# Gate and up projections: sign-flipped Winograd factors, with two of the weight sums formed by accumulating DMA

A Trainium2 kernel in Tile, reviewed for correctness before it was run.

## The reference

~~~python
import math
import jax, jax.numpy as jnp
from jax import lax
import numpy as np
D_MODEL = 2048
BATCH = 1
SEQ = 512
DEPTH = 1
CHUNK = 64
Q_BLOCK = 128
EPS = 1e-6
ROPE_THETA = 10000.0
M_HEADS = 4
M_DV = D_MODEL // 2 // M_HEADS
M_DQK = M_DV // 2
M_CONV = 4
GATE_CAP = 15.0
M_WIDTH = M_HEADS * M_DV
A_HEADS = 8
A_DH = D_MODEL // 2 // A_HEADS // 2
A_DV = 2 * A_DH
A_WIDTH = A_HEADS * A_DV
D_FF = -(-8 * D_MODEL // (3 * 256)) * 256
N_MQK = M_HEADS * M_DQK
IN_SIZES = (N_MQK, N_MQK, M_WIDTH, M_WIDTH, M_HEADS, M_HEADS,
            2 * A_HEADS * A_DH, 2 * A_HEADS * A_DH, A_WIDTH)
N_IN = sum(IN_SIZES)
kernel_name = "hybrid_mlstm_diffattn_block"
def rmsnorm(x, g):
    x32 = x.astype(jnp.float32)
    y = x32 * lax.rsqrt(jnp.mean(x32 * x32, axis=-1, keepdims=True) + EPS)
    return (y * g.astype(jnp.float32)).astype(x.dtype)
def split_proj(p):
    idx = np.cumsum(np.array(IN_SIZES))[:-1].tolist()
    return jnp.split(p, idx, axis=-1)
def rope(t, pos):
    half = t.shape[-1] // 2
    inv = ROPE_THETA ** (-jnp.arange(half, dtype=jnp.float32) / half)
    ang = pos.astype(jnp.float32)[:, None] * inv[None, :]
    cos = jnp.cos(ang).astype(t.dtype)
    sin = jnp.sin(ang).astype(t.dtype)
    t1, t2 = t[..., :half], t[..., half:]
    return jnp.concatenate([t1 * cos - t2 * sin, t2 * cos + t1 * sin], axis=-1)
def causal_conv(x, w, b):
    K = w.shape[0]
    S = x.shape[1]
    xp = jnp.pad(x, ((0, 0), (K - 1, 0), (0, 0)))
    y = b
    for j in range(K):
        y = y + xp[:, j:j + S] * w[j]
    return y
def mlstm_chunkwise(q, k, v, i_pre, f_pre):
    B, H, S, Dqk = q.shape
    Dv = v.shape[-1]
    NC = S // CHUNK
    q = q.astype(jnp.float32) * (Dqk ** -0.5)
    k = k.astype(jnp.float32)
    v = v.astype(jnp.float32)
    logf = jax.nn.log_sigmoid(f_pre.astype(jnp.float32))
    logi = i_pre.astype(jnp.float32)
    def to_chunks(t):
        return jnp.moveaxis(t.reshape((B, H, NC, CHUNK) + t.shape[3:]), 2, 0)
    qc, kc, vc, ic, fc = map(to_chunks, (q, k, v, logi, logf))
    causal = jnp.tril(jnp.ones((CHUNK, CHUNK), dtype=bool))
    def step(carry, xs):
        C, n, m = carry
        qb, kb, vb, ib, fb = xs
        b = jnp.cumsum(fb, axis=-1)
        logD = jnp.where(causal, b[..., :, None] - b[..., None, :] + ib[..., None, :], -jnp.inf)
        inter = b + m[..., None]
        m_t = jnp.maximum(inter, jnp.max(logD, axis=-1))
        Dw = jnp.exp(logD - m_t[..., None])
        inter_w = jnp.exp(inter - m_t)
        s = jnp.einsum('bhtd,bhsd->bhts', qb, kb) * Dw
        num = inter_w[..., None] * jnp.einsum('bhtd,bhde->bhte', qb, C) \
            + jnp.einsum('bhts,bhse->bhte', s, vb)
        den = inter_w * jnp.einsum('bhtd,bhd->bht', qb, n) + jnp.sum(s, axis=-1)
        h = num / jnp.maximum(jnp.abs(den), jnp.exp(-m_t))[..., None]
        bL = b[..., -1]
        w_log = bL[..., None] - b + ib
        m_new = jnp.maximum(bL + m, jnp.max(w_log, axis=-1))
        decay = jnp.exp(bL + m - m_new)
        kw = kb * jnp.exp(w_log - m_new[..., None])[..., None]
        C_new = decay[..., None, None] * C + jnp.einsum('bhsd,bhse->bhde', kw, vb)
        n_new = decay[..., None] * n + jnp.sum(kw, axis=2)
        return (C_new, n_new, m_new), h
    init = (jnp.zeros((B, H, Dqk, Dv), jnp.float32),
            jnp.zeros((B, H, Dqk), jnp.float32),
            jnp.zeros((B, H), jnp.float32))
    _, hc = lax.scan(step, init, (qc, kc, vc, ic, fc))
    return jnp.moveaxis(hc, 0, 2).reshape(B, H, S, Dv)
def diff_attention(q, k, v, lam):
    B, H, _, S, Dh = q.shape
    NB = S // Q_BLOCK
    scale = Dh ** -0.5
    key_chunk = jnp.arange(S) // CHUNK
    qb = jnp.moveaxis(q.reshape(B, H, 2, NB, Q_BLOCK, Dh), 3, 0)
    v32 = v.astype(jnp.float32)
    def block(args):
        qblk, start = args
        s = jnp.einsum('bhcqd,bhckd->bhcqk', qblk, k,
                       preferred_element_type=jnp.float32) * scale
        q_chunk = (start + jnp.arange(Q_BLOCK)) // CHUNK
        mask = key_chunk[None, :] <= q_chunk[:, None]
        p = jax.nn.softmax(jnp.where(mask, s, -jnp.inf), axis=-1)
        a = p[:, :, 0] - lam * p[:, :, 1]
        return jnp.einsum('bhqk,bhkv->bhqv', a, v32)
    out = lax.map(block, (qb, jnp.arange(NB) * Q_BLOCK))
    return jnp.moveaxis(out, 0, 2).reshape(B, H, S, v.shape[-1])
def setup_inputs(seed: int = 0) -> dict:
    key = jax.random.key(seed)
    ks = jax.random.split(key, 20)
    f32 = jnp.float32
    def nrm(k, shape, s):
        return s * jax.random.normal(k, shape, f32)
    return {
        "x": nrm(ks[0], (BATCH, SEQ, D_MODEL), 1.0),
        "norm1_g": 1.0 + nrm(ks[1], (DEPTH, D_MODEL), 0.02),
        "w_in": nrm(ks[2], (DEPTH, D_MODEL, N_IN), D_MODEL ** -0.5),
        "conv_w": nrm(ks[3], (DEPTH, M_CONV, 2 * N_MQK), M_CONV ** -0.5),
        "conv_b": nrm(ks[4], (DEPTH, 2 * N_MQK), 0.02),
        "b_igate": nrm(ks[5], (DEPTH, M_HEADS), 0.1),
        "b_fgate": jnp.linspace(3.0, 6.0, M_HEADS, dtype=f32)[None, :] + nrm(ks[6], (DEPTH, M_HEADS), 0.1),
        "mnorm_g": 1.0 + nrm(ks[7], (DEPTH, M_HEADS, M_DV), 0.02),
        "lambda_q1": nrm(ks[8], (DEPTH, A_DH), 0.1),
        "lambda_k1": nrm(ks[9], (DEPTH, A_DH), 0.1),
        "lambda_q2": nrm(ks[10], (DEPTH, A_DH), 0.1),
        "lambda_k2": nrm(ks[11], (DEPTH, A_DH), 0.1),
        "subln_g": 1.0 + nrm(ks[12], (DEPTH, A_DV), 0.02),
        "w_out": nrm(ks[13], (DEPTH, M_WIDTH + A_WIDTH, D_MODEL), (M_WIDTH + A_WIDTH) ** -0.5),
        "norm2_g": 1.0 + nrm(ks[14], (DEPTH, D_MODEL), 0.02),
        "w_gate": nrm(ks[15], (DEPTH, D_MODEL, D_FF), D_MODEL ** -0.5),
        "w_up": nrm(ks[16], (DEPTH, D_MODEL, D_FF), D_MODEL ** -0.5),
        "w_down": nrm(ks[17], (DEPTH, D_FF, D_MODEL), D_FF ** -0.5),
        "final_g": 1.0 + nrm(ks[18], (D_MODEL,), 0.02),
    }
def reference(x, norm1_g, w_in, conv_w, conv_b, b_igate, b_fgate, mnorm_g,
              lambda_q1, lambda_k1, lambda_q2, lambda_k2, subln_g, w_out,
              norm2_g, w_gate, w_up, w_down, final_g):
    B, S, _ = x.shape
    pos = jnp.arange(S)
    for l in range(DEPTH):
        h = rmsnorm(x, norm1_g[l])
        proj = h @ w_in[l]
        mq, mk, mv, mo, mi, mf, aq, ak, av = split_proj(proj)
        qk = jax.nn.silu(causal_conv(jnp.concatenate([mq, mk], axis=-1), conv_w[l], conv_b[l]))
        mq, mk = qk[..., :N_MQK], qk[..., N_MQK:]
        mq = mq.reshape(B, S, M_HEADS, M_DQK).transpose(0, 2, 1, 3)
        mk = mk.reshape(B, S, M_HEADS, M_DQK).transpose(0, 2, 1, 3)
        mv_h = mv.reshape(B, S, M_HEADS, M_DV).transpose(0, 2, 1, 3)
        i_pre = GATE_CAP * jnp.tanh((mi + b_igate[l]).astype(jnp.float32) / GATE_CAP)
        f_pre = GATE_CAP * jnp.tanh((mf + b_fgate[l]).astype(jnp.float32) / GATE_CAP)
        hm = mlstm_chunkwise(mq, mk, mv_h, i_pre.transpose(0, 2, 1), f_pre.transpose(0, 2, 1))
        hm = rmsnorm(hm, mnorm_g[l][:, None, :]).astype(x.dtype)
        hm = hm.transpose(0, 2, 1, 3).reshape(B, S, M_WIDTH) * jax.nn.sigmoid(mo)
        aq_h = rope(aq.reshape(B, S, A_HEADS, 2, A_DH).transpose(0, 2, 3, 1, 4), pos)
        ak_h = rope(ak.reshape(B, S, A_HEADS, 2, A_DH).transpose(0, 2, 3, 1, 4), pos)
        av_h = av.reshape(B, S, A_HEADS, A_DV).transpose(0, 2, 1, 3)
        lam_init = 0.8 - 0.6 * math.exp(-0.3 * l)
        lam = (jnp.exp(jnp.sum(lambda_q1[l].astype(jnp.float32) * lambda_k1[l].astype(jnp.float32)))
               - jnp.exp(jnp.sum(lambda_q2[l].astype(jnp.float32) * lambda_k2[l].astype(jnp.float32)))
               + lam_init)
        ha = diff_attention(aq_h, ak_h, av_h, lam)
        ha = rmsnorm(ha, subln_g[l]) * (1.0 - lam_init)
        ha = ha.transpose(0, 2, 1, 3).reshape(B, S, A_WIDTH).astype(x.dtype)
        x = x + jnp.concatenate([hm, ha], axis=-1) @ w_out[l]
        h2 = rmsnorm(x, norm2_g[l])
        x = x + (jax.nn.silu(h2 @ w_gate[l]) * (h2 @ w_up[l])) @ w_down[l]
    return rmsnorm(x, final_g)
_drawn_inputs = setup_inputs
def setup_inputs(seed=0):
    import zlib
    import numpy as np
    out = dict(_drawn_inputs(seed))
    spreads = {}
    factors = {'conv_b': 8.0,
     'b_igate': 64.0,
     'mnorm_g': 89.601,
     'lambda_k1': 8.0,
     'lambda_q2': 8.0,
     'subln_g': 65.441,
     'norm2_g': 12.471,
     'final_g': 22.878}
    for name, (base, spread) in spreads.items():
        noise = np.random.default_rng([zlib.crc32(name.encode()), seed]).standard_normal(out[name].shape)
        drawn = base * np.exp(spread * noise) if base else spread * noise
        out[name] = __import__('jax').numpy.asarray(drawn.astype(out[name].dtype))
    for name, factor in factors.items():
        out[name] = (out[name] * factor).astype(out[name].dtype)
    return out
~~~

## The kernel before

This version passed the check below.

Parts that the change does not touch are left out, as marked.

~~~python
import math
from contextlib import ExitStack
from functools import partial
from itertools import chain
import concourse.bass as bass
import concourse.tile as tile
from concourse import mybir
F32 = mybir.dt.float32
F32R = mybir.dt.float32r
AF = mybir.ActivationFunctionType
ALU = mybir.AluOpType
AX = mybir.AxisListType
S = 512
D = 2048
KT = D // 128
NFB = 5632 // 256
NWARM = 9
NSP = 4
CHUNKS = [4, 2]
EPS = 1e-6
CAP = 15.0
LAM_INIT = 0.8 - 0.6 * math.exp(0.0)
PACK = [("g2", 16), ("mg", 8), ("sg", 1), ("cw", 32), ("cb", 8), ("bg", 8),
        ("lam", 256), ("ident", 128), ("tri", 128), ("ones", 128)]
PACK_N = sum(n for _, n in PACK)
def build(nc, tc, ctx, a, out):
    def pool(name, bufs, **kw):
        return ctx.enter_context(tc.tile_pool(name=name, bufs=bufs, **kw))
# ... lines 29 to 32 left out
    PS = bass.MemoryType.PSUM
    def banks_of(*pools):
        st = ExitStack()
        return st, [st.enter_context(tc.tile_pool(name=n, bufs=b, space=PS, reuse_waits="tile")) for n, b in pools]
    psum = list(banks_of(("acc", 4), ("aux", 4)))
    dram = pool("dr", 1, space=bass.MemoryType.DRAM)
    def stage(*pools):
        st = ExitStack()
        return st, [st.enter_context(tc.tile_pool(name=n, bufs=b, reuse_waits="tile")) for n, b in pools]
# ... lines 42 to 46 left out
    def tA():
        return pa.tile([128, 512], F32R, tag="A", name=nm("A"))
    def tS(dt=F32):
        return pS.tile([128, 516], dt, tag="S", name=nm("S"))
    def tT(dt=F32):
        return pT.tile([128, 512], dt, tag="T", name=nm("T"))
    def tacc():
        return psum[1][0].tile([128, 512], F32, tag="acc", name=nm("acc"))
    def taux():
        return psum[1][1].tile([128, 512], F32, tag="aux", name=nm("aux"))
    def tc_(n, p=128, name="c"):
        return cp.tile([p, n], F32, tag=nm("t" + name), name=nm(name))
    def tsm(n, p=128, tag="sm"):
        return pc.tile([p, n], F32, tag=tag, name=nm(tag), bufs=1 if n > 64 else 6 if n == 1 else 2)
    junk = tc_(512, name="junk")
    V, SC, G, PE = nc.vector, nc.scalar, nc.gpsimd, nc.tensor
# ... lines 63 to 74 left out
    def split(hi, lo, src, scale=None):
        if scale is None:
            SC.copy(hi, src)
            V.tensor_tensor(lo, src, hi.bitcast(F32), ALU.subtract)
        else:
            SC.activation(hi, src, AF.Copy, scale=scale)
            V.scalar_tensor_tensor(lo, src, scale, hi.bitcast(F32), ALU.mult, ALU.subtract)
    seq, issued, used, limit = [], [], [0], [0]
    LA = 2
    def issue():
        src, n = seq[len(issued)]
        raw = pW.tile([128, 1024], F32, tag="raw", name=nm("raw"), bufs=7)
        hi = pW.tile([128, 1024], F32R, tag="whi", name=nm("whi"))
        lo = pW.tile([128, 1024], F32R, tag="wlo", name=nm("wlo"))
        parts = 1 if issued else 2
        m = n // parts
        for p in range(parts):
            cs = slice(p * m, p * m + m)
            nc.sync.dma_start(raw[:, cs], src[:, cs])
            split(hi[:, cs], lo[:, cs], raw[:, cs])
            if not issued and p == 0:
                load_x((1,))
        issued.append((hi, lo))
# ... lines 98 to 109 left out
    def slot():
        now[0] += 1
        if queue:
            f = queue[0]
            f[2] += f[1]
            while f[2] >= 1.0 - 1e-9:
                f[2] -= 1.0
                if next(f[0], StopIteration) is StopIteration:
                    queue.pop(0)
                    break
# ... lines 120 to 128 left out
    def proj_tok(ng, n, xh, xl, evac, at=None):
        accs = [tacc() for _ in range(4)]
        for g in range(ng):
            if at is not None:
                at(g)
            wh, wl = granule()
            for tt in range(4):
# ... lines 136 to 143 left out
                slot()
    def proj_feat(xh, xl, banks, done):
        for g in range(4):
            wh, wl = granule()
            for f in range(2):
                for j in range(4):
                    k = 4 * g + j
                    cs = slice(j * 256 + f * 128, j * 256 + f * 128 + 128)
                    first, last = k == 0, k == 15
                    PE.matmul(banks[f], wh[:, cs], xh[k], start=first, stop=False)
                    PE.matmul(banks[f], wh[:, cs], xl[k], start=False, stop=False)
                    PE.matmul(banks[f], wl[:, cs], xh[k], start=False, stop=last)
                    if j % 2 == 1:
                        if last:
# ... lines 158 to 198 left out
    def scalars():
# ... lines 200 to 205 left out
        SC.activation(le, ls, AF.Exp)
        V.tensor_tensor(neglam, le[:, 1:2], le[:, 0:1], ALU.subtract)
        V.tensor_scalar(neglam, neglam, -LAM_INIT, None, ALU.add)
        V.tensor_scalar(sg8, c["sg"], 1.0 - LAM_INIT, None, ALU.mult)
# ... lines 210 to 234 left out
    C = (slice(0, 64), slice(64, 128))
    def queries(acc):
        r = rope(acc)
        res = []
        for i in range(2):
            t = tS(F32R)[:, :512]
            SC.copy(t[C[i], :], r[C[i], :])
            V.tensor_tensor(t[C[1 - i], :], r[C[i], :], t[C[i], :].bitcast(F32), ALU.subtract)
            res.append(t)
        return res
    def keys(acc):
        r = rope(acc)
        his, los = [], []
        for i in range(2):
            t, l = tS(F32R)[:, :512], tS(F32R)[:, :512]
            SC.copy(t[C[i], :], r[C[i], :])
            G.tensor_copy(t[C[1 - i], :], t[C[i], :])
            V.tensor_tensor(l[C[i], :], r[C[i], :], t[C[i], :].bitcast(F32), ALU.subtract)
            G.tensor_copy(l[C[1 - i], :], l[C[i], :])
            his.append(t)
# ... lines 255 to 399 left out
    for h in range(8):
        banks = [tacc(), tacc()]
        qk = []
        proj_feat(xh, xl, banks, lambda f: qk.append((queries, keys)[f](banks[f])))
        heads.append((now[0], qk))
    mvh = [[None, None] for _ in range(4)]
    mvl = [[None, None] for _ in range(4)]
    gsb = tc_(32, name="gsb")
    def mv_tiles(tt, pr):
        if mvh[tt][pr] is None:
            for m, x in ((mvh, 1.0), (mvl, 0.0)):
                m[tt][pr] = tS(F32R)[:, :516].rearrange("p (a d) -> p a d", a=2)
# ... lines 412 to 430 left out
    def gates():
# ... lines 432 to 438 left out
        cr = tsm(16, tag="gc")
        V.scalar_tensor_tensor(cr, u1, -1.0, e, ALU.add, ALU.subtract)
        ru = tsm(16, tag="gr")
        V.reciprocal(ru, u1)
        V.tensor_tensor(cr, cr, ru, ALU.mult)
        lf = tsm(16, tag="glf")
        SC.activation(lf, u1, AF.Ln)
        V.tensor_tensor(lf, cr, lf, ALU.subtract)
        yield
        ps = taux()
        PE.matmul(ps[:, 0:16], tri, lf, start=True, stop=True)
        PE.matmul(ps[:, 16:32], ones, lf, start=True, stop=True)
        F = tc_(32, name="F")
# ... lines 452 to 454 left out
        V.scalar_tensor_tensor(u.rearrange("p (t g) -> p t g", g=4), thv[:, :, 0:4], CAP,
                               F[:, 0:16].rearrange("p (t g) -> p t g", g=4), ALU.mult, ALU.subtract)
        yield
        ps = taux()
# ... lines 459 to 461 left out
        M = tsm(128, p=16, tag="Mr")
# ... lines 463 to 480 left out
        md = dram.tile([16, 128], F32, name="md")
# ... lines 482 to 523 left out
    def mlstm(h, q, k):
# ... lines 525 to 527 left out
        mbv = mb.rearrange("p (i t) -> p i t", i=4)
        nc.sync.dma_start(mbv, src)
        mmv = mm.rearrange("p (i t) -> p i t", i=4)
        G.affine_select(mmv, mbv, pattern=[[0, 4], [1, 128]], compare_op=ALU.is_ge, fill=1e30, base=0,
                        channel_multiplier=-1)
        for _ in range(6):
            yield
        n = [tS(), tS()]
        for p in range(2):
            P = {}
            for j2 in range(p + 1):
                s = taux()
                for J in (2 * j2, 2 * j2 + 1):
                    ks = slice(J * 128, J * 128 + 128)
                    qr = slice(p * 256, p * 256 + 256)
                    three(s[:, J % 2 * 256:J % 2 * 256 + 256], k[0][:, ks], k[1][:, ks], q[0][:, qr], q[1][:, qr],
                          True, True)
                d, hi, lo = tT(), tT(F32R), tT(F32R)
                for J in (2 * j2, 2 * j2 + 1):
                    for I in (2 * p, 2 * p + 1):
                        if I >= J:
                            b = (J * 4 + I) * 4 + h
                            o = J % 2 * 256 + I % 2 * 128
                            SC.activation(d[:, o:o + 128], (mmv if I == J else mbv)[:, I, :], AF.Exp,
                                          scale=-1.0, bias=gt["bias"][:, b:b + 1])
                            P[J, I] = hi[:, o:o + 128], lo[:, o:o + 128]
                for cs in (slice(0, 512),) if j2 < p else (slice(0, 256), slice(384, 512)):
                    V.scalar_tensor_tensor(d[:, cs], s[:, cs], qs, d[:, cs], ALU.mult, ALU.mult)
                    split(hi[:, cs], lo[:, cs], d[:, cs])
                yield
            yield
            for I in (2 * p, 2 * p + 1):
                ps = taux()
                for J in range(I + 1):
                    three(ps[:, 0:258], *P[J, I], mvh[J][h // 2][:, h % 2, :], mvl[J][h // 2][:, h % 2, :],
                          J == 0, J == I)
                i = I * 4 + h
                dn = tsm(1, tag="dn")
                V.tensor_copy(dn, ps[:, 256:257])
                V.scalar_tensor_tensor(dn, dn, -1.0, dn, ALU.mult, ALU.max)
                V.tensor_tensor(rr[:, i:i + 1], dn, gt["clamp"][:, i:i + 1], ALU.max)
                SC.activation(junk[:, :256], ps[:, 0:256], AF.Square, accum_out=mss[:, i:i + 1])
                SC.copy(n[I // 2][:, (I % 2) * 256:(I % 2) * 256 + 256], ps[:, 0:256])
                yield
        num.append(n)
    for h in range(4):
        banks = [tacc(), tacc()]
        qk = []
        proj_feat(xh, xl, banks, lambda f: qk.append(conv(banks[f], 2 * h + f)))
        drain()
        fill(mlstm(h, *qk), 15, 15.5 if h < 3 else 24)
    msc = tc_(16, name="msc")
    def mnorm():
        V.reciprocal(rr, rr)
        var = tsm(16, tag="var16")
        V.tensor_tensor(var, mss, rr, ALU.mult)
        V.tensor_tensor(var, var, rr, ALU.mult)
        V.tensor_scalar(var, var, 1.0 / 256, EPS, ALU.mult, ALU.add)
        rsqrt(msc, var, 16)
        V.tensor_tensor(msc, msc, rr, ALU.mult)
        V.tensor_scalar(msc, msc, 0.5, None, ALU.mult)
    hmT = []
    def mo_proj(ch):
        hm = []
        def evac(tt, acc):
            t = tS()
            SC.activation(t[:, :512], acc, AF.Tanh, scale=hrstd[:, tt:tt + 1])
            for hh in range(2):
                h = 2 * ch + hh
                cs = slice(hh * 256, hh * 256 + 256)
                V.tensor_scalar(t[:, cs], t[:, cs], 1.0, msc[:, tt * 4 + h:tt * 4 + h + 1], ALU.add, ALU.mult)
                V.tensor_tensor(t[:, cs], t[:, cs], num[h][tt // 2][:, (tt % 2) * 256:(tt % 2) * 256 + 256], ALU.mult)
            hm.append(t)
        def at(g):
            if ch == 0 and g == 6:
                drain()
                mnorm()
        proj_tok(8, 512, xh, xl, evac, at)
        return hm
    def hm_split(ch, hm):
        for j in range(4):
            ps = taux()
            for tt in range(4):
                PE.transpose(ps[:, tt * 128:tt * 128 + 128], hm[tt][:, j * 128:j * 128 + 128], ident)
            hi, lo = tA(), tA()
            split(hi, lo, ps, scale=c["mg"][:, ch * 4 + j:ch * 4 + j + 1])
            hmT.append((hi, lo))
            yield
    hm0 = mo_proj(0)
    def ha_split():
        for hf in haf:
            hi, lo = tA(), tA()
            split(hi, lo, hf[:, :512])
            haT.append((hi, lo))
            yield
    fill(chain(hm_split(0, hm0), ha_split()), 12, 28)
    hm1 = mo_proj(1)
    drain()
    fill(hm_split(1, hm1), 4, 14)
    x1d = dram.tile([4, 4, 128, 512], F32, name="x1d")
    ss2 = tc_(16, name="ss2")
    late = []
    h2 = [{} for _ in range(4)]
    class Rows:
        def __init__(self, i):
            self.i = i
        def __getitem__(self, k):
            return (haT + hmT)[k][self.i]
    def tX(dt=F32):
        return late[1].tile([128, 512], dt, tag="x", name=nm("x"), bufs=12)
    def tH(n):
        if n < 2:
            return late[2].tile([128, 512], F32R, tag="h", name=nm("h"), bufs=28)
        return tA()
    def h2_sums(n, xs, ms):
        v = xs.rearrange("p (m j t c) -> p m j t c", m=2, j=2, t=2)
        X = lambda j, t: v[:, ms, j - 1, t - 1, :]
        def put(name, src):
            if name not in h2[n]:
                h2[n][name] = tH(n), tH(n)
            hi, lo = (t.rearrange("p (m c) -> p m c", m=2)[:, ms] for t in h2[n][name])
            split(hi, lo, src)
        def tmp():
            return tX().rearrange("p (m c) -> p m c", m=2)[:, ms]
        put("X11", X(1, 1))
        T1, T2 = tmp(), tmp()
        V.tensor_tensor(T1, X(1, 2), X(1, 1), ALU.subtract)
        V.tensor_tensor(T2, X(2, 2), T1, ALU.subtract)
        put("T2", T2)
        yield
        V.tensor_tensor(X(1, 2), X(2, 2), X(1, 2), ALU.subtract)
        put("T3", X(1, 2))
        put("T1", T1)
        put("X21", X(2, 1))
        yield
        V.tensor_tensor(X(2, 1), X(2, 1), T2, ALU.subtract)
        put("T4", X(2, 1))
        put("X22", X(2, 2))
        yield
    def h2_turn(n, xs, x1, j):
        ps = taux()
        for tt in range(4):
            PE.transpose(ps[:, tt * 128:tt * 128 + 128], x1[tt][:, j * 128:j * 128 + 128], ident)
        SC.activation(xs[:, j * 512:j * 512 + 512], ps, AF.Copy, scale=c["g2"][:, n * 4 + j:n * 4 + j + 1])
    def tXS():
        return late[3].tile([128, 2048], F32, tag="xs", name=nm("xs"), bufs=1)
    def h2_split(n, x1):
        xs = tXS()
        for j in range(4):
            h2_turn(n, xs, x1, j)
            yield
        yield from h2_sums(n, xs, slice(0, 2))
    def open_late():
        drain()
        early.close()
        st, pools = stage(("lx", 1), ("lh", 1), ("ls", 1))
        late.extend([st] + pools)
    for n in range(4):
        x1 = []
        def load_x1():
            for tt in range(4):
                t = tX()
                x1.append(t)
                V.tensor_copy(t[:, 0:1], msc[:, 0:1])
                nc.sync.dma_start(t, a["x"][tt * 128:tt * 128 + 128, n * 512:n * 512 + 512])
        def at(g):
            if g == 4:
                if n == 0:
                    open_late()
                load_x1()
        def evac(tt, acc):
            t = x1[tt]
            V.tensor_tensor(t, acc, t, ALU.add)
            SC.activation(junk, t, AF.Square, accum_out=ss2[:, tt * 4 + n:tt * 4 + n + 1])
            G.dma_start(x1d[tt, n], t)
        proj_tok(8, 512, Rows(0), Rows(1), evac, at)
        drain()
        if n < 3:
            fill(h2_split(n, x1), 7, 16)
    def col_stats(dst, ss):
        var = tsm(4, tag="var")
        V.tensor_reduce(var, ss.rearrange("p (a b) -> p a b", a=4), AX.X, ALU.add)
        V.tensor_scalar(var, var, 1.0 / D, EPS, ALU.mult, ALU.add)
        rsqrt(dst, var, 4)
    rstd2 = tc_(4, name="rstd2")
    bc2 = bc1
    actd = dram.tile([2, NFB, 2, 128, 512], F32, name="actd")
    actv = dram.tile([2, 7, 2 * NSP, 128, 512], F32, name="actv")
    LAP = 2
    ORDER = ["P1", "P6", "P7", "P5", "P2", "P4", "P3"]
    RIGHT = {"P1": "X11", "P6": "T2", "P7": "T3", "P5": "T1", "P2": "X21", "P4": "T4", "P3": "X22"}
    def tW(tag, dt=F32, bufs=3):
        return pW.tile([128, 1024], dt, tag=tag, name=nm(tag), bufs=bufs)
    DOWN = ["P1", "P5", "P3", "P7", "P2", "P6", "P4"]
    more = []
    def tR():
        return more[1].tile([128, 1024], F32, tag="raw2", name=nm("raw2"), bufs=7)
    def left_factors():
        def loads(w, g):
            r = []
            for q in range(4):
                t = tW("raw", bufs=7)
                nc.sync.dma_start(t, a[w][g, q])
                r.append(t)
            return r
        def parts(src):
            hi, lo = tW("whi", F32R), tW("wlo", F32R)
            split(hi, lo, src)
            return hi, lo
        todo = [(w, g) for g in range(NFB) for w in ("w_g", "w_u")]
        nxt = loads(*todo[0])
        for i in range(len(todo)):
            w11, w12, w21, w22 = nxt
            yield parts(w11)
            s1 = tW("raw", bufs=7)
            V.tensor_tensor(s1, w21, w22, ALU.add)
            V.tensor_tensor(w21, w11, w21, ALU.subtract)
            V.tensor_tensor(w11, s1, w11, ALU.subtract)
            yield parts(w11)
            yield parts(w21)
            yield parts(s1)
            if i + 1 < len(todo):
                nxt = loads(*todo[i + 1])
            yield parts(w12)
            yield parts(w22)
            V.tensor_tensor(w12, w12, w11, ALU.subtract)
            yield parts(w12)
        def load(u, i, h):
            j, n = ((0, 0), (0, 1), (1, 1), (1, 0))[i]
            t = tR() if (h if u else i > 1) else tW("raw", bufs=7)
            nc.sync.dma_start(t, a["w_ds"][u // 2, u % 2, j, n, h])
            return t
        order = [(u, i, h) for u in range(2 * NSP) for i in range(4) for h in range(2)]
        got = {}
        pos = [0]
        def upto(k):
            while pos[0] < min(k, len(order)):
                got[order[pos[0]]] = load(*order[pos[0]])
                pos[0] += 1
        upto(4)
        for u in range(2 * NSP):
            for pi, name in enumerate(DOWN):
                if u or pi:
                    upto(8 * u + (8, 8, 8, 10, 10, 12, 14)[pi])
                for h in range(2):
                    B11, B12, B22, B21 = (got.get((u, i, h)) for i in range(4))
                    t, o = {"P1": (B11, None), "P5": (B11, B12), "P3": (B22, None), "P7": (B12, B22),
                            "P2": (B21, None), "P6": (B11, B22), "P4": (B21, B11)}[name]
                    if o is not None:
                        V.tensor_tensor(t, t, o, ALU.add)
                    yield parts(t)
    gen = left_factors()
    ahead = []
    def factor(lap=LAP):
        while len(ahead) <= lap:
            ahead.append(next(gen, None))
        return ahead.pop(0)
    def product(bank, w, name, ms=range(8)):
        for m in ms:
            cs = slice(m * 128, m * 128 + 128)
            xs = slice(m % 2 * 256, m % 2 * 256 + 256)
            hi, lo = (t[:, xs] for t in h2[m // 2][name])
            PE.matmul(bank, w[0][:, cs], hi, start=m == 0, stop=False)
            PE.matmul(bank, w[0][:, cs], lo, start=False, stop=False)
            PE.matmul(bank, w[1][:, cs], hi, start=False, stop=m == 7)
    def stats2():
        col_stats(rstd2, ss2)
        yield
        row_broadcast(bc2, rstd2)
        yield
    st2 = stats2()
    L, R = slice(0, 256), slice(256, 512)
    cur_v = {}
    more_a, nAA = [], [0]
    def tAA():
        nAA[0] += 1
        if (nAA[0] - 1) % 38 < 32:
            return tA()
        return more_a[0].tile([128, 512], F32R, tag="aa", name=nm("aa"))
    def variant(ci, name, into):
        v = ["P1", "P7", "P2", "P4", "P5", "P6", "P3"].index(name)
        into[name] = []
        for h in range(2):
            into[name].append((tAA(), tAA()))
            for p in range(2):
                nc.sync.dma_start(into[name][h][p].bitcast(F32), actv[p, v, 2 * ci + h])
    later = []
    def group(scale, done, first=False, last=False):
        banks = {}
        ps, u, C1, C2 = (tX() for _ in range(4))
        def bank(name):
            if name not in banks:
                banks[name] = (tacc, taux)[len(banks) % 2]()[:, L]
            return banks[name]
        def add(out_, name, other):
            V.tensor_tensor(out_, banks[name], other, ALU.add)
        def after(name):
            if later and name in ("P1", "P6", "P7", "P2"):
                later.pop(0)()
            if name == "P1":
                SC.copy(ps[:, L], banks[name])
            if name == "P6":
                add(u[:, L], name, ps[:, L])
            if name == "P7":
                add(u[:, R], name, u[:, L])
            if name == "P5":
                add(C2[:, R], name, u[:, R])
                add(ps[:, R], name, u[:, L])
            if name == "P2":
                add(C1[:, L], name, ps[:, L])
            if name == "P4":
                add(C2[:, L], name, u[:, R])
                done(1, C2)
            if name == "P3":
                add(C1[:, R], name, ps[:, R])
                done(0, C1)
        order = list(ORDER)
        if first:
            xs = tXS()
            ws = {}
            for i, name in enumerate(order[:3]):
                ws[name] = factor(0)
                product(bank(name), ws[name], name_of(name), range(6))
                if i < 2:
                    for j in (2 * i, 2 * i + 1):
                        h2_turn(3, xs, x1, j)
                    for _ in h2_sums(3, xs, slice(i, i + 1)):
                        pass
            for name in order[:3]:
                product(bank(name), ws[name], name_of(name), range(6, 8))
                after(name)
            order = order[3:]
            next(st2)
        for name in order:
            w = factor()
            product(bank(name), w, name_of(name))
            if first and name == "P2":
                next(st2)
            after(name)
            if last:
                i = {"P1": 0, "P6": 1, "P5": 2, "P4": 3}.get(name)
                if i is not None:
                    variant(0, DOWN[i], cur_v)
    def name_of(p):
        return RIGHT[p]
    for g in range(NFB):
        sl = [None, None]
        def gate(i, t):
            V.tensor_tensor(t, t, bc2, ALU.mult)
            SC.activation(t, t, AF.Silu)
            sl[i] = t
        def up(i, t):
            V.tensor_tensor(t, t, sl[i], ALU.mult)
            def halves(t):
                hi, lo = tX(F32R)[:, :t.shape[1]], t.bitcast(F32R)
                split(hi, lo, t)
                return hi, lo
            if g >= 4 * NSP:
                def keep(t, g=g, i=i):
                    for p, r in enumerate(halves(t)):
                        G.dma_start(actd[p, g, i], r.bitcast(F32))
                later.append(partial(keep, t))
                return
            sl[i] = t
            if i == 1:
                return
            C1, C2 = sl
            Sa, Sb = tX(), tX()
            V.tensor_tensor(Sa[:, L], C1[:, R], C2[:, R], ALU.subtract)
            V.tensor_tensor(Sa[:, R], Sa[:, L], C1[:, L], ALU.subtract)
            V.tensor_tensor(Sb[:, L], C2[:, L], Sa[:, R], ALU.add)
            V.tensor_tensor(C1[:, R], C1[:, L], C1[:, R], ALU.subtract)
            cs = slice(g % 2 * 256, g % 2 * 256 + 256)
            def keep(k, t, g=g, cs=cs):
                for p, r in enumerate(halves(t)):
                    r = r.bitcast(F32)
                    if k == 6:
                        G.dma_start(actv[p, 6, g // 2, :, cs], r)
                    else:
                        G.dma_start(actv[p, k:k + 2, g // 2, :, cs].rearrange("v p c -> p v c"),
                                    r.rearrange("p (v c) -> p v c", v=2))
            later.extend(partial(keep, k, t) for k, t in ((0, C1), (2, C2), (4, Sa), (6, Sb[:, L])))
        group(None, gate, first=g == 0)
        group(None, up, last=g == NFB - 1)
    for f in later:
        f()
    late[0].close()
    mst, (pM, pAA) = stage(("mm", 1), ("aa", 6))
    more_a.append(pAA)
    more.extend(stage(("rr", 1)))
    more[1:] = more[1]
    class Gated:
        def __init__(self, b0, nb):
            self.b0, self.nb, self.got = b0, nb, []
        def more(self, new):
            if len(self.got) < 2 * self.nb:
                b = self.b0 + len(self.got) // 2
                for i in range(2):
                    self.got.append((new(), new()))
                    for p in range(2):
                        nc.sync.dma_start(self.got[-1][p].bitcast(F32), actd[p, b, i])
    M = [{}, {}]
    psum[0].close()
    pst, (pP1,) = banks_of(("p1", 2))
    psum[:] = banks_of(("pair", 2))
    chunks = [Gated(4 * NSP, CHUNKS[0]), Gated(4 * NSP + CHUNKS[0], CHUNKS[1])]
    NEXT = {(0, 3): 0, (0, 5): 1, (1, 1): 2, (1, 2): 3, (1, 3): 4, (1, 4): 5, (1, 5): 6}
    def product_down(banks, w, name, h, fresh_, done_):
        for m in range(2):
            rs = slice(m * 512, m * 512 + 512)
            hi, lo = got_v[name][h]
            for tt in range(2):
                ts = slice(m * 256 + tt * 128, m * 256 + tt * 128 + 128)
                three(banks[tt], hi[:, ts], lo[:, ts], w[0][:, rs], w[1][:, rs],
                      fresh_ and h == 0 and m == 0, done_ and h == 1 and m == 1)
    for u in range(2 * NSP):
        ci, dg = divmod(u, 2)
        if dg == 0:
            cur_v = [cur_v if ci == 0 else cur_v[1], {}]
        got_v = cur_v[0]
        for pi, name in enumerate(DOWN):
            if u == 0 and pi < 3:
                variant(0, DOWN[4 + pi], got_v)
            nxt = NEXT.get((dg, pi))
            if nxt is not None:
                if ci + 1 < NSP:
                    variant(ci + 1, DOWN[nxt], cur_v[1])
                elif nxt < CHUNKS[0]:
                    chunks[0].more(tAA)
            if name == "P1":
                if ci == 0:
                    M[dg][name] = pP1.tile([128, 1024], F32, tag="p1", name=nm("p1"))
                bank, fresh_, done_ = M[dg][name], ci == 0, ci == NSP - 1
            else:
                bank, fresh_, done_ = psum[1][0].tile([128, 1024], F32, tag="pair", name=nm("pair")), True, True
            banks = bank[:, 0:512], bank[:, 512:1024]
            for h in range(2):
                product_down(banks, factor(), name, h, fresh_, done_)
            if name == "P1":
                continue
            if ci == 0:
                M[dg][name] = pM.tile([128, 1024], F32, tag="M", name=nm("M"), bufs=12)
                SC.copy(M[dg][name], bank)
            else:
                V.tensor_tensor(M[dg][name], bank, M[dg][name], ALU.add)
    psum[0].close()
    psum[:] = banks_of(("acc", 4))
    more[0].close()
    limit[0] = len(seq)
    last, (pB,) = stage(("fb", 1),)
    x1 = [[None] * 4 for _ in range(4)]
    def combine(dg):
        P1, P2, P3, P4, P5, P6, P7 = (M[dg][f"P{i}"] for i in range(1, 8))
        def out_(t, i, n):
            for tl in range(2):
                tt = 2 * i + tl
                x1[tt][2 * dg + n] = t[:, tl * 512:tl * 512 + 512]
                SC.activation(x1[tt][2 * dg + n], x1[tt][2 * dg + n], AF.Copy, scale=rstd2[:, tt:tt + 1])
                G.dma_start(x1[tt][2 * dg + n], x1d[tt, 2 * dg + n], accum_op=ALU.add)
        V.tensor_tensor(P2, P2, P1, ALU.add)
        out_(P2, 0, 0)
        V.tensor_tensor(P6, P6, P1, ALU.add)
        yield
        V.tensor_tensor(P7, P7, P6, ALU.add)
        V.tensor_tensor(P4, P4, P7, ALU.add)
        out_(P4, 1, 0)
        yield
        V.tensor_tensor(P3, P3, P5, ALU.add)
        V.tensor_tensor(P3, P3, P6, ALU.subtract)
        out_(P3, 0, 1)
        yield
        V.tensor_tensor(P5, P5, P7, ALU.subtract)
        out_(P5, 1, 1)
        yield
    def tB():
        return pB.tile([128, 512], F32R, tag="b", name=nm("b"), bufs=14)
    ssf = tc_(16, name="ssf")
    class Part:
        def __init__(self, g, i):
            self.g, self.i = g, i
        def __getitem__(self, k):
            return self.g.got[k][self.i]
    spare = iter([tAA] * 22 + [tB] * 14 + [tAA] * 4)
    def tL():
        return next(spare)()
    wL = [[], []], [[], []], [[], []], [[], []]
    def last_weights():
        for b in range(CHUNKS[-1]):
            for n in range(4):
                r = tW("raw", bufs=7)
                nc.sync.dma_start(r, a["w_d"][NFB - CHUNKS[-1] + b, n])
                yield
                for j in range(2):
                    hi, lo = tL(), tL()
                    split(hi, lo, r[:, j * 512:j * 512 + 512])
                    wL[n][0].append(hi)
                    wL[n][1].append(lo)
                yield
    q, nb = chunks[0], CHUNKS[0]
    wait = last_weights()
    steps = chain(combine(0), combine(1))
    for n in range(4):
        def evac(tt, acc):
            t = x1[tt][n]
            V.scalar_tensor_tensor(t, acc, rstd2[:, tt:tt + 1], t, ALU.mult, ALU.add)
        def at(g):
            if g < 2:
                next(steps)
            if n > 0 and (n, g) != (3, 3):
                next(wait, None)
                if n > 1:
                    next(wait, None)
# ... lines 1040 to 1050 left out
    for i in range(2):
        t = tW("raw", bufs=7)
        nc.sync.dma_start(t, a["final_g"][:, i * 1024:i * 1024 + 1024].broadcast_to([128, 1024]))
        fg += [t[:, 0:512], t[:, 512:1024]]
# ... lines 1055 to 1083 left out
def _layout(np, inp):
# ... lines 1085 to 1119 left out
    i = np.arange(128)
    parts = {
        "g2": cols(inp["norm2_g"][0]), "mg": cols(inp["mnorm_g"][0]),
        "sg": cols(inp["subln_g"][0]), "cw": cw, "cb": cb,
# ... lines 1124 to 1127 left out
    }
    pack = np.concatenate([parts[n] for n, _ in PACK], axis=1)
    arrays = {
        "x": x, "xT": x.T.reshape(KT, 128, S), "pack": pack, "rot": rot, "g1": cols(inp["norm1_g"][0]), "final_g": inp["final_g"].reshape(1, D),
# ... lines 1132 to 1135 left out
def program(arrays):
# ... lines 1137 to 1139 left out
    a = {k: nc.dram_tensor(f"in_{k}_dram", v.shape, mybir.dt.from_np(v.dtype), kind="ExternalInput").ap()
         for k, v in arrays.items()}
    out = nc.dram_tensor("out_0_dram", (S, D), F32, kind="ExternalOutput").ap()
# ... lines 1143 to 1152 left out
~~~

## The change

The seven-product Winograd scheme for the gate and up projections is rewritten so that every combination of weight blocks is a sum instead of a difference. Two of the four combinations, w21+w22 and w11+w21, can then be built while loading: a plain DMA brings the first block and an accumulating DMA from the gpsimd queue adds the second. This takes two full-width subtractions and additions per weight off the Vector engine. The signs that change are absorbed where the products are combined, by subtracting in `after` where it used to add.

~~~diff
--- before.py
+++ after.py
@@ -724,11 +724,13 @@
         return more[1].tile([128, 1024], F32, tag="raw2", name=nm("raw2"), bufs=7)
     def left_factors():
         def loads(w, g):
             r = []
-            for q in range(4):
+            for q, q2 in ((0, None), (2, 3), (0, 2), (1, None), (3, None)):
                 t = tW("raw", bufs=7)
                 nc.sync.dma_start(t, a[w][g, q])
+                if q2 is not None:
+                    G.dma_start(t, a[w][g, q2], accum_op=ALU.add)
                 r.append(t)
             return r
         def parts(src):
             hi, lo = tW("whi", F32R), tW("wlo", F32R)
@@ -736,22 +738,19 @@
             return hi, lo
         todo = [(w, g) for g in range(NFB) for w in ("w_g", "w_u")]
         nxt = loads(*todo[0])
         for i in range(len(todo)):
-            w11, w12, w21, w22 = nxt
+            w11, s1, s3, w12, w22 = nxt
             yield parts(w11)
-            s1 = tW("raw", bufs=7)
-            V.tensor_tensor(s1, w21, w22, ALU.add)
-            V.tensor_tensor(w21, w11, w21, ALU.subtract)
-            V.tensor_tensor(w11, s1, w11, ALU.subtract)
+            V.tensor_tensor(w11, w11, s1, ALU.add)
             yield parts(w11)
-            yield parts(w21)
+            yield parts(s3)
             yield parts(s1)
             if i + 1 < len(todo):
                 nxt = loads(*todo[i + 1])
             yield parts(w12)
             yield parts(w22)
-            V.tensor_tensor(w12, w12, w11, ALU.subtract)
+            V.tensor_tensor(w12, w12, w11, ALU.add)
             yield parts(w12)
         def load(u, i, h):
             j, n = ((0, 0), (0, 1), (1, 1), (1, 0))[i]
             t = tR() if (h if u else i > 1) else tW("raw", bufs=7)
@@ -820,24 +819,26 @@
                 banks[name] = (tacc, taux)[len(banks) % 2]()[:, L]
             return banks[name]
         def add(out_, name, other):
             V.tensor_tensor(out_, banks[name], other, ALU.add)
+        def less(out_, name, other):
+            V.tensor_tensor(out_, banks[name], other, ALU.subtract)
         def after(name):
             if later and name in ("P1", "P6", "P7", "P2"):
                 later.pop(0)()
             if name == "P1":
                 SC.copy(ps[:, L], banks[name])
             if name == "P6":
-                add(u[:, L], name, ps[:, L])
+                V.tensor_tensor(u[:, L], ps[:, L], banks[name], ALU.subtract)
             if name == "P7":
                 add(u[:, R], name, u[:, L])
             if name == "P5":
-                add(C2[:, R], name, u[:, R])
-                add(ps[:, R], name, u[:, L])
+                less(C2[:, R], name, u[:, R])
+                V.tensor_tensor(ps[:, R], u[:, L], banks[name], ALU.subtract)
             if name == "P2":
                 add(C1[:, L], name, ps[:, L])
             if name == "P4":
-                add(C2[:, L], name, u[:, R])
+                less(C2[:, L], name, u[:, R])
                 done(1, C2)
             if name == "P3":
                 add(C1[:, R], name, ps[:, R])
                 done(0, C1)
~~~

## The check

The check is the build for the chip, then a run in the instruction-level simulator with its race detector on. The run must end, and the outputs must be finite and agree with the reference within bounds. The ways it can end:

A. it passes
B. a data race: two accesses to the same memory (SBUF, PSUM or DRAM) that nothing orders, a PSUM bank conflict among them
C. a semaphore race: a wait that different increments can meet, or an increment or clear that is not ordered with a wait and can change what the wait sees
D. deadlock or hang: instructions wait on each other for ever, whether the build finds the cycle, the simulator stops, or the run times out
E. NaN or inf turns up in an output or on the way
F. wrong values: finite, but they differ from the reference by more than the check allows
G. a read of memory that was never written or still holds another tile's data, or an access out of bounds
H. the build refuses the kernel: no space, an operand or instruction that the hardware rules do not allow, or a check of the builder such as low-precision accumulation
I. the chip stops the program with an error

## The review, before the run

**Algebra (highest risk, since four signs move at once).** The layout is unchanged, so blocks 0..3 are still A11, A12, A21, A22. Put B21 = -A21 and B22 = -A22 and apply the old scheme to (A11, A12, B21, B22).
- The old S1 becomes -(A21+A22) = -s1.
- The old S2 = S1-A11 becomes -(A11+s1), the negative of the new `w11`.
- The old S3 = A11-B21 becomes A11+A21 = `s3`.
- The old S4 = A12-S2 becomes A12 plus the new `w11`.

So P6, P5 and P4 now arrive negated, while P1, P7, P2 and P3 keep their sign. The combinations follow:
- `u[:, L]` = ps - P6 is U2, and `u[:, R]` = P7 + u[L] is U3.
- `ps[:, R]` = u[L] - P5 is U2 plus the old-scheme P5.
- C1 = (P1+P2, P3+ps[R]) is unchanged in meaning.
- The flipped second row gives -C22 = U3 - P5, so C22 = P5 - U3. `less(C2[:, R], ...)` computes bank minus other, which is that.
- C21 = P4 - U3 in the same way.

SiLU therefore sees the true sign. The right factors, including T4 = X21 - T2, are untouched.

**Order of factors.** The yields are w11, w11+s1, s3, s1, w12, w22, w12+w11. They match `ORDER` P1, P6, P7, P5, P2, P4, P3. There are still seven per weight, so the hand-over to the down factors (and the late opening of `raw2`) does not move. The unpack `w11, s1, s3, w12, w22` matches the tuple in `loads`.

**Accumulating DMA.** `nc.sync.dma_start(t, ...)` writes the whole tile. `G.dma_start(t, ..., accum_op=ALU.add)` then reads and rewrites it. The Trainium skill's page "DMA: Bandwidth & Descriptors" says that accumulation needs the software path, and that an earlier DMA to the same bytes must have completed first. The issuer is gpsimd. Both DMAs name the same tile, so Tile sees a write after a write and makes gpsimd wait for the load. The splits and the Vector add depend on the accumulate. `combine` already accumulates from DRAM into an SBUF F32 tile. Shapes are [128, 1024] F32 on both sides.

**Slots of `raw` (least trusted).** There are seven. When `nxt = loads(...)` runs, w11, w12 and w22 of the present weight are still needed. Before, 3+4 = 7 fitted exactly; now it is 3+5 = 8.
- The eighth tile, the next w22, must wait until one of the three is released.
- In code order the first release is the present w22, after `parts(w22)`, which stands later in the code than the load.
- That split needs a `whi`/`wlo` slot, of which `tW` gives three. The slot is freed by the P7 product three factors earlier, which needs PSUM banks and `x` tiles.
- None of these needs the next w22, nor any later `raw` tile.
- Tiles of the tag are taken in code order, so the present weight always owns its five slots before the next takes any. Two are free at once, s3 and s1 free two more, and w22 or w11 frees the fifth.

Other ready work may pass the blocked load, so there is no slot cycle.

**Gpsimd queue.** It now mixes accumulates with the `keep` stores. The two accumulates belong to the second and third tiles of a load, neither of which is the eighth. The emitted order puts each accumulate after its load and the releases before it, so a store queued behind one is only delayed.

**In-place updates.** `V.tensor_tensor(w11, w11, s1, ALU.add)` follows the split that reads the old w11, and s1 is only read. The final `w12 + w11` reads w11 after it became the triple sum, as needed. Tile orders all of these.

**PSUM.** In the two reversed subtractions the bank is the second operand and the first is in SBUF. The skill's PSUM page allows a Vector instruction one PSUM input, and there is one. Bank lifetimes and accumulation flags do not change.

**Numerics.** Sums of independent weights have the same size as the differences had. All are F32, and the hi/lo splits are as before.

**Safe besides:** SBUF space (same tags and counts); the first group with `factor(0)` (three `whi` tiles, as before); the last weight (no next load).

Chances: A 87%, B 3%, C 1%, D 4%, E 0.5%, F 2%, G 0.5%, H 1.5%, I 0.5%.

Forecast: A

## The result

The version passed the check. It also gave the right result on a Trainium2 chip.

## An earlier try

An earlier version of this change deadlocked:

~~~text
DeadlockException: Deadlock detected!
Tile A_2767_17484 (needed by I-17486, InstDMACopy from kernel.py::812) is waiting for a slot of tag 'A' of pool 'pa' (bufs=32); all of that tag's slots are held by A_1359_7014, A_1360_7015, A_1363_7022, A_1364_7023, A_1368_7045, A_1369_7046, A_1370_7049, A_1371_7050, A_1372_7053, A_1373_7054, A_1374_7070, A_1375_7071, A_1376_7074, A_1377_7075, A_1405_7265, A_1406_7266, A_1409_7273, A_1410_7274, A_1411_7278, A_1412_7279, A_1413_7282, A_1414_7283, A_1415_7286, A_1416_7287, A_1417_7291, A_1418_7292, A_1419_7295, A_1420_7296, A_2760_17446, A_2761_17447, A_2762_17450, A_2763_17451.
Tile x_1588_8515 (needed by I-8647, InstTensorTensor from kernel.py::824) is waiting for a slot of tag 'x' of pool 'lx' (bufs=12); all of that tag's slots are held by x_1463_7574, x_1464_7575, x_1491_7803, x_1492_7804, x_1525_8044, x_1526_8045, x_1553_8273, x_1554_8274, x_1557_8281, x_1558_8282, x_1585_8512, x_1586_8513.
Tile acc_1640_8891 (needed by I-8892, InstMatmult from kernel.py::789) is waiting for a slot of tag 'acc' of pool 'acc' (bufs=4); all of that tag's slots are held by acc_1608_8654, acc_1614_8716, acc_1623_8757, acc_1634_8829.
[cut]
~~~

From that version to this one:

~~~diff
--- before.py
+++ after.py
@@ -817,18 +817,20 @@
         def bank(name):
             if name not in banks:
                 banks[name] = (tacc, taux)[len(banks) % 2]()[:, L]
             return banks[name]
         def add(out_, name, other):
             V.tensor_tensor(out_, banks[name], other, ALU.add)
         def less(out_, name, other):
             V.tensor_tensor(out_, banks[name], other, ALU.subtract)
         def after(name):
+            if later and name in ("P1", "P6", "P7", "P2"):
+                later.pop(0)()
             if name == "P1":
                 SC.copy(ps[:, L], banks[name])
             if name == "P6":
                 V.tensor_tensor(u[:, L], ps[:, L], banks[name], ALU.subtract)
             if name == "P7":
                 add(u[:, R], name, u[:, L])
             if name == "P5":
                 less(C2[:, R], name, u[:, R])
                 V.tensor_tensor(ps[:, R], u[:, L], banks[name], ALU.subtract)
~~~

## Which parts matter

Each of these was run through the same check:

- the change without its part at lines 728 to 731 (from `for q in range(4):`) of the kernel before: was refused by the build ("ValueError: not enough values to unpack (expected 5, got 4) /   line 909, in build: group(None, gate, first=g == 0) /   line 848, in group: ws[name] = factor(0)")
- the change without its part at lines 740 to 747 (from `w11, w12, w21, w22 = nxt`) of the kernel before: was refused by the build ("ValueError: too many values to unpack (expected 4) /   line 914, in build: group(None, gate, first=g == 0) /   line 853, in group: ws[name] = factor(0)")
- the change without its part at lines 753 to 753 (from `V.tensor_tensor(w12, w12, w11, ALU.subtract)`) of the kernel before: gave wrong values ("output 0 (1, 512, 2048): relative error 8.565e-01 (under 2e-2 is asked for); farthest at (0, 434, 1064): -63.459129333496094 for 65.67489624023438")

## Why

**Signs.** The left factors now yield A11, A11+s1, s3, s1, A12, A22 and A12+(A11+s1), in the order of `ORDER`. Compared with the old scheme on a negated second block row, P6, P5 and P4 arrive negated. `after` absorbs this:
- `V.tensor_tensor(u[:, L], ps[:, L], banks[name], ALU.subtract)` gives P1 - P6.
- `V.tensor_tensor(ps[:, R], u[:, L], banks[name], ALU.subtract)` removes the negated P5.
- Both `less(C2...)` calls compute bank minus U3, so the second block row leaves with its true sign before `Silu`.

Each flip needs its partner. The run without the change to `V.tensor_tensor(w12, w12, w11, ALU.subtract)` shows it for one flip. Only P3's factor was then wrong, P3 enters only `C1[:, R]`, and the relative error was 8.565e-01 against a bound of 2e-2. Leaving out one flip in `after`, or swapping the operands of `less`, was not run. By the algebra either gives wrong values.

**Tuple of loads.** `loads` returns five tiles and `w11, s1, s3, w12, w22 = nxt` unpacks five. Changing either side alone was refused by the build with the two ValueErrors. A five-tile list in another order would unpack cleanly and give wrong products (not run).

**Load, then accumulate.** `nc.sync.dma_start(t, a[w][g, q])` and `G.dma_start(t, a[w][g, q2], accum_op=ALU.add)` name the same tile. Tile therefore orders the second after the first completes, and the splits after the second. Two issuing queues alone would order nothing. The clean race detector and the right result on the chip agree with this.

**`raw` slots.** When the next loads are issued, w11, w12 and w22 are still needed. With five new tiles that makes eight for seven slots. The eighth waits for a release that needs nothing from it: at the latest the split of the present w22, later in the code. The passing run shows no cycle. It does not show whether the eighth tile ever waited.

**`x` slots.** The pool has twelve, and the earlier try ran out of them. It lacked `later.pop(0)()` in `after`, so the `keep` callbacks ran only at `for f in later: f()`, after the whole loop.

Tile numbers show the holders, since a group takes four names at once and `Sa, Sb` take the two just before the next group. No callback ran, so every earlier up trip still holds its tiles, and the counting starts at g=0:
- g=0 up holds C1, C2, Sa and Sb: 1463, 1464, 1491, 1492.
- g=1 up holds 1525, 1526, 1553, 1554.
- g=2 gate holds its results 1557 and 1558.
- g=2 up holds ps and u: 1585 and 1586.

That is twelve. The waiter x_1588 is C2 of that last group, first written by `less` at P5. In code order it stands before the `keep` calls that would release the first eight tiles, and those calls come after every remaining group. C2 waits for them, and each `keep` call first writes a new `x` tile of its own (`hi` in `halves`); tiles of the tag are taken in code order, which puts these calls behind C2. The gate results cannot go either, because this up group still has to read them.

The `acc` waiter fits as a consequence, since banks are not emptied behind a blocked evacuation. So does the `A` waiter: 28 of its holders match the factor tiles that `tH` places in `A` for n = 2 and 3.

In this version an up trip with `g < 4 * NSP` queues four callbacks. The next group pops four, at P1, P6, P7 and P2.

**Not settled.** The margin of the passing output, the speed gained, and the behaviour with fewer `raw` buffers are not shown.

## On a chip

The result states that this version also gave the right result on a Trainium2 chip. The open point was the accumulating DMA: the Trainium skill's page "DMA: Bandwidth & Descriptors" says it reads its destination and writes it later, with nothing holding the bytes in between, so it depends on the wait for the load's completion. How many chip runs were made is not shown.

## The review in hindsight

The forecast of A was right. The step that decided it was writing the new factors as the old scheme on B21 = -A21 and B22 = -A22, and following P6, P5 and P4 through every line of `after`. The run with `w12` left unflipped shows that the sign inside P3's factor is load-bearing; the signs in `after` were not tried one by one.

The eight-for-seven count on `raw` was also correct and was closed by naming the release.

One place was left uncounted, though the printed change keeps its tiles and pops as they were in the version that passed. The slot argument says a freed slot "needs PSUM banks and `x` tiles" and goes straight on to "None of these needs the next w22". The twelve `x` slots were never counted, although the rewritten `after` also holds the `later.pop(0)()` that empties them. Counting C1, C2, Sa and Sb per up trip against the four pops of the next group would have checked that place too. The earlier try shows that it can deadlock.

## What to carry to other kernels

When signs move through a fast matrix scheme, write the new factors as the old ones with some blocks negated, and follow each product to every line that combines it; one missed flip gave an error of 8.565e-01. When a function that also drives deferred work is rewritten, check that the draining line is still there, and count the tiles the queued callbacks hold against the pool. An accumulating DMA needs the earlier write of the same bytes complete before it starts, since the queue alone does not order the two.
